# A change to a kernel

A Trainium2 kernel in raw Bass for eight cores. Each change is traced through the code before it is run; then its result is given, and at the end why.

## The inputs

From the reference program:

~~~python
D_MODEL = 1024
BATCH = 8
SEQ = 2048
DEPTH = 1
D_CONV = 1024
CONV_W = 3
N_HEADS = 16
HEAD_DIM = 64
N_KV = 4
GROUP = N_HEADS // N_KV
D_ATT = N_HEADS * HEAD_DIM
D_KV = N_KV * HEAD_DIM
CMP_LEN = 32
CMP_STRIDE = 16
CMP_HID = 128
SLC_LEN = 64
N_SEL = 8
WINDOW = 512
Q_BLOCK = 64
N_MIXERS = 2
NORM_EPS = 1e-6
SPLITS = (D_CONV, D_CONV, D_CONV, D_CONV,
          D_ATT,
          D_KV, D_KV, D_KV, D_KV, D_KV, D_KV,
          3 * N_HEADS,
          D_ATT,
          N_MIXERS * D_MODEL)
N_IN = 4 * D_CONV + 2 * D_ATT + 6 * D_KV + 3 * N_HEADS + N_MIXERS * D_MODEL
def setup_inputs(seed: int = 0) -> dict:
    key = jax.random.key(seed)
    ks = jax.random.split(key, 16)
    nrm = lambda k, shape, scale: jax.random.normal(k, shape, jnp.float32) * scale
    return {
        "x": nrm(ks[0], (BATCH, SEQ, D_MODEL), 1.0),
        "norm_w": 1.0 + nrm(ks[1], (DEPTH, D_MODEL), 0.02),
        "w_in": nrm(ks[2], (DEPTH, D_MODEL, N_IN), D_MODEL ** -0.5),
        "conv_w": nrm(ks[3], (DEPTH, CONV_W, D_CONV), CONV_W ** -0.5),
        "conv_b": nrm(ks[4], (DEPTH, D_CONV), 0.02),
        "cmp_pe_k": nrm(ks[5], (DEPTH, CMP_LEN, HEAD_DIM), 0.1),
        "cmp_pe_v": nrm(ks[6], (DEPTH, CMP_LEN, HEAD_DIM), 0.1),
        "cmp_w1_k": nrm(ks[7], (DEPTH, CMP_LEN * HEAD_DIM, CMP_HID), (CMP_LEN * HEAD_DIM) ** -0.5),
        "cmp_w2_k": nrm(ks[8], (DEPTH, CMP_HID, HEAD_DIM), CMP_HID ** -0.5),
        "cmp_w1_v": nrm(ks[9], (DEPTH, CMP_LEN * HEAD_DIM, CMP_HID), (CMP_LEN * HEAD_DIM) ** -0.5),
        "cmp_w2_v": nrm(ks[10], (DEPTH, CMP_HID, HEAD_DIM), CMP_HID ** -0.5),
        "w_proj_a": nrm(ks[11], (DEPTH, D_CONV, D_MODEL), D_CONV ** -0.5),
        "w_proj_b": nrm(ks[12], (DEPTH, D_ATT, D_MODEL), D_ATT ** -0.5),
        "w_out": nrm(ks[13], (DEPTH, D_MODEL, D_MODEL), D_MODEL ** -0.5),
        "final_norm_w": 1.0 + nrm(ks[14], (D_MODEL,), 0.02),
    }
~~~

## The kernel

This version passes the check below. Parts that the changes do not touch are left out, as marked.

~~~python
from collections import namedtuple
import ml_dtypes
import numpy as np
import concourse.bass as bass
import concourse.mybir as mybir
from concourse.bass_utils import run_bass_kernel_spmd
F32 = mybir.dt.float32
BF16 = mybir.dt.bfloat16
AF = mybir.ActivationFunctionType
ALU = mybir.AluOpType
D = 1024
T = 2048
NH = 16
NG = 4
HD = 64
N_IN = 9776
NEG = -30000.0
EPS = 1e-6
O_HA, O_B, O_C, O_ZA, O_Q = 0, 1024, 2048, 3072, 4096
O_KC, O_VC, O_KS, O_VS, O_KW, O_VW = 5120, 5376, 5632, 5888, 6144, 6400
O_GN, O_ZB, O_GM = 6656, 6704, 7728
NCMP = 127
def _bf16r(x):
    u = np.ascontiguousarray(x, dtype=np.float32).view(np.uint32).astype(np.uint64)
    r = ((u + 0x7FFF + ((u >> 16) & 1)) >> 16) << 16
    return (r & 0xFFFFFFFF).astype(np.uint32).view(np.float32)
def _consts():
    c = {}
    c["ident"] = np.eye(128, dtype=np.float32)
    k = np.arange(128)[:, None]
    t = np.arange(128)[None, :]
    c["tri"] = np.stack([np.where(k <= t, 0.0, NEG), np.where(k > t, 0.0, NEG)], 1).astype(np.float32)
    tt = np.arange(T)
    key = np.arange(T)
    alk = np.stack([np.ones(T), np.ones(T), 64.0 * (key // 64), 64.0 * (key // 64), key % 64, key % 64, 64.0 * (key // 64), key % 64]).astype(np.float32)
    E = NEG * (key[None, :] // 64 == np.arange(32)[:, None]).astype(np.float32)
# ... lines 37 to 43 left out
    c["kaug_c"] = np.tile(kc[:, :, None, :], (1, 1, NG, 1)).reshape(64, 4, NG * NCMP).astype(np.float32)
# ... lines 45 to 53 left out
        slo = _bf16r(np.float32(slopes[h] - shi).reshape(1))[0]
        slo2 = _bf16r(np.float32(np.float64(slopes[h]) - np.float64(shi) - np.float64(slo)).reshape(1))[0]
        qal[0, h], qal[1, h] = ahi, alo
        qal[2, h], qal[3, h], qal[4, h], qal[5, h] = shi, slo, shi, slo
        qal[6, h], qal[7, h] = slo2, slo2
    c["qal"] = qal
    cs = 16 * np.arange(NCMP)
    ce = cs + 31
    ss = 64 * np.arange(32)
    ov = ((cs[:, None] <= ss[None, :] + 63) & (ce[:, None] >= ss[None, :])).astype(np.float32)
    vcc = np.concatenate([np.ones((NCMP, 1), np.float32), ov], 1)
    c["vcc"] = np.tile(vcc[:, None, :], (1, NG, 1))
    cur = (tt // 64)[:, None]
    j = np.arange(32)[None, :]
    forced = (j == 0) | (j == cur) | (j == cur - 1)
    F = np.where(forced, 100.0, np.where(j <= cur, 0.0, -100.0)).astype(np.float32)
    c["fimp"] = np.ascontiguousarray(F.reshape(16, 128, 32).transpose(1, 0, 2))
    return {n: np.ascontiguousarray(a).astype(ml_dtypes.bfloat16) for n, a in c.items()}
_CONST_SHAPES = {"ident": [128, 128], "tri": [128, 2, 128], "kaug_s": [64, T], "kaug_w": [32, T],
                 "kaug_c": [64, 4, NG * NCMP], "stair": [32, T], "qal": [8, NH, T], "vcc": [NCMP, NG, 33],
                 "fimp": [128, 16, 32]}
_IN_SHAPES = {"x": [T, D], "w_in": [D, N_IN], "nw_b": [128, D], "conv_wT": [128, 8, 3], "conv_bT": [128, 8],
              "peT_k": [64, 64], "peT_v": [64, 64], "w1k": [2048, 128], "w1v": [2048, 128],
              "w2k": [128, 64], "w2v": [128, 64], "wpa": [D, D], "wpb": [D, D], "wo": [D, D], "fnw_b": [128, D]}
Step = namedtuple("Step", "n kind G g tg hl kt r i_lo i_hi first last unit c w")
Job = namedtuple("Job", "k seg kind a b i n slot")
CONV_UNITS = [0, 2, 2, 3, 0, 2, 2, 3, 0, 2, 2, 3, 1, 3, 3, 4]
O_CONV = {"h": O_HA, "c": O_C, "a": O_ZA, "b": O_B}
CONV_KINDS = "hcab"
def _plan_steps():
    segs, n, unit, c, w = {}, 0, 0, 0, 0
    def add(seg, kind, G, hl, kts):
        nonlocal n, unit, c, w
        tg = G % 4
        for kt in kts:
            r = kt - 4 * tg
            i_hi = min(3, r + 4) if kind == "w" else 3
            segs.setdefault(seg, []).append(
                Step(n, kind, G, G // 4, tg, hl, kt, r, 0 if kind == "c" else max(0, r), i_hi,
                     kt == kts[0], kt == kts[-1], unit, c, w))
            n += 1
        unit += 1
        if kind == "c":
            c += 1
        else:
            w += 1
    for hl in range(4):
        add(-1, "c", 0, hl, [0])
    for G in range(16):
        tg = G % 4
        for hl in range(4):
            add(G, "w", G, hl, list(range(max(0, 4 * tg - 4), 4 * tg + 4)))
        for hl in range(4):
            add(G, "s", G, hl, list(range(4 * tg + 4)))
            if G < 15:
                for nxt in ((0, 1), (2,), (3,), ())[hl]:
                    add(G, "c", G + 1, nxt, [0])
    return segs
def _parts(kind):
    return {"n": 1, "o": 2}.get(kind, 8)
def _plan_jobs(segs):
    by_seg = {-1: []}
    for tg in range(4):
        front = [("kc", p, tg) for p in range(4)]
        if tg < 3:
            front += [("Q", tg, 0), ("Q", tg, 1)]
        by_seg[-1] += front + [("K", 0, tg), ("V", 0, tg)]
    unit = 0
    for G in range(16):
        g, tg = G // 4, G % 4
        conv = []
        for _ in range(CONV_UNITS[G]):
            conv += [(kind, unit // 4, unit % 4) for kind in CONV_KINDS]
            unit += 1
        jobs = [("Q", G + 3, 0), ("Q", G + 3, 1)] if G + 3 < 16 else []
        jobs += conv
        if g + 1 < NG:
            jobs += [("K", g + 1, tg), ("V", g + 1, tg)]
        mid = len(jobs) // 2 if G < 15 else len(jobs)
        jobs[mid:mid] = [("z", G, 0), ("z", G, 1)]
        if G:
            jobs.insert((len(jobs) * 3) // 5, ("o", G - 1, 0))
        jobs.insert(2 if tg == 0 else 3, ("n", G, 0))
        by_seg[G] = jobs
    assert unit == 32
    out, count, quota = [], {}, []
    for seg in sorted(by_seg):
        steps = segs.get(seg, [])
        total = sum(_parts(kind) for kind, _, _ in by_seg[seg])
        given = [(total * (i + 1)) // len(steps) for i in range(len(steps))]
        if seg >= 0:
            quota += [g1 - g0 for g0, g1 in zip([0] + given, given)]
        else:
            quota += [0] * len(steps)
        done = 0
        for pos, (kind, a, b) in enumerate(by_seg[seg]):
            done += _parts(kind)
            at = -1 if seg < 0 else steps[[x >= done for x in given].index(True)].n
            n_front = len(by_seg[-1])
            k = len(out)
            slot = 2 + k % 4 if seg < 0 else 6 + (k - n_front) % 2
            out.append(Job(k, seg, kind, a, b, count.get(kind, 0), at, slot))
            count[kind] = count.get(kind, 0) + 1
    return out, quota
SEGS = _plan_steps()
STEPS = [s for seg in sorted(SEGS) for s in SEGS[seg]]
N_STEPS = len(STEPS)
JOBS, QUOTA = _plan_jobs(SEGS)
FRONT = [j for j in JOBS if j.seg < 0]
DENSE = [j for j in JOBS if j.seg >= 0]
JOB = {(j.kind, j.a, j.b): j for j in JOBS}
SEG_END = {seg: SEGS[seg][-1].n + 1 for seg in SEGS}
def build_nc():
    nc = bass.Bass("TRN2", target_bir_lowering=False)
    dr = {}
    for n, s in list(_IN_SHAPES.items()) + list(_CONST_SHAPES.items()):
        dr[n] = nc.dram_tensor(n, s, BF16 if n in _CONST_SHAPES else F32, kind="ExternalInput").ap()
    out_d = nc.dram_tensor("out", [T, D], F32, kind="ExternalOutput").ap()
    a_d = nc.dram_tensor("scr_a", [8, 128, T], BF16, kind="Internal").ap().rearrange("k p t -> p k t")
    b_d = nc.dram_tensor("scr_b", [8, 128, T], BF16, kind="Internal").ap().rearrange("k p t -> p k t")
# ... lines 174 to 177 left out
    PS = [nc.alloc_psum_tensor("psb%d" % i, [128, 512], F32) for i in range(8)]
    psbf = lambda i: PS[i][:, :].bitcast(BF16)
    total = 212000 // 32 * 32
    arena = nc.alloc_sbuf_tensor("s_arena", [128, total // 4], F32)
    base = nc.sbuf_base - total
    place = {"at": 0, "end": total}
    def ar(n, shp, dt):
        size = -(-int(np.prod(shp[1:])) * (4 if dt == F32 else 2) // 32) * 32
        t = nc.alloc_sbuf_tensor_at("s_" + n, shp, dt, offset=base + place["at"])
        place["at"] += size
        assert place["at"] <= place["end"], (n, place["at"], place["end"])
        return t
    hT = ar("hT", [128, 8, T], BF16)
    ident = ar("ident", [128, 128], BF16)
# ... lines 192 to 198 left out
    Q = ar("Q", [128, 4, T], BF16)
    at_V = place["at"]
    V2s = [ar("V2%d" % i, [128, 16, 2, 65], BF16) for i in range(2)]
# ... lines 202 to 207 left out
    tri = ar("tri", [128, 2, 128], BF16)
    gates = ar("gates", [128, 16, 48], F32)
    KC = ar("KC", [128, 4, NG * NCMP], BF16)
    VC = ar("VC", [NCMP, NG, 97], BF16)
# ... lines 212 to 253 left out
    xns = [nc.alloc_sbuf_tensor_at("s_xn%d" % i, [128, D], BF16, offset=base + at_u + 2048 * i) for i in range(4)]
    def wslot(n, off, shp):
        return nc.alloc_sbuf_tensor_at("s_" + n, shp, BF16, offset=base + off)
    at_wa = at_V + 2 * 4160
# ... lines 258 to 293 left out
    s_job = sem("dense_mm")
# ... lines 295 to 298 left out
    s_S, s_exp, s_pv, s_O = [sem(n) for n in ("scores", "exp", "pv", "O_unit")]
# ... lines 300 to 309 left out
    def wa_loads(i):
        return sum(4 if wa_blocks[m][0] == "KV" else 1 for m in range(i % 4, i + 1, 4))
    def wa_last_job(i):
        name = wa_blocks[i]
        if name == "KC":
            return JOB["kc", 1, 3]
        if name == "VC":
            return JOB["kc", 3, 3]
        kind, g = name
        return {"Q": JOB["Q", 4 * g + 3, 1], "KV": JOB["V", g, 3]}.get(kind) or JOB["z", 4 * g + 3, 1]
    def tcols(tg):
        return slice(tg * 512, (tg + 1) * 512)
    def read_out(j):
        return {"kc": (s_kce, j.i + 1), "Q": (s_q, 2 * j.i + 2), "K": (s_k, 2 * j.i + 2),
                "V": (s_v, j.i + 1), "z": (s_zs, j.i + 1), "n": (s_nq, 4 * j.i + 4), "o": (s_oT, j.i + 1),
                "h": (s_has, j.i + 1), "c": (s_u, j.i + 1), "a": (s_sz, j.i + 1), "b": (s_yb, j.i + 1)}[j.kind]
    def pe_transpose_x(tt):
        tensor.wait_ge(s_xn, tt + 1)
        if tt >= 2:
            tensor.wait_ge(s_hT, tt - 1)
        pv = psbf(tt % 2)
        for k in range(8):
            mm = tensor.transpose(pv[:, k * 128:(k + 1) * 128], xns[tt % 4][:, k * 128:(k + 1) * 128], ident[:, :])
        mm.then_inc(s_xT, 1)
    def pe_dense(jobs, ring):
        for pos, j in enumerate(jobs):
            bank = PS[j.slot]
            if pos >= ring:
                tensor.wait_ge(*read_out(jobs[pos - ring]))
                if jobs[pos - ring].kind == "kc":
                    tensor.wait_ge(s_kco, jobs[pos - ring].i + 1)
            elif j.seg == 0 and pos < 2:
                tensor.wait_ge(s_gat, 2)
            if j.kind in ("kc", "Q", "K"):
                if j.kind == "kc":
                    (slot, _), c0, tg = wa_at[("KC", "VC")[j.a // 2]], 128 * (j.a % 2), j.b
                    tensor.wait_ge(l_wa[slot], 16)
                elif j.kind == "Q":
                    (slot, _), c0, tg = wa_at["Q", j.a // 4], 128 * j.b, j.a % 4
                    tensor.wait_ge(l_wa[slot], 16 * wa_loads(wa_blocks.index(("Q", j.a // 4))))
                else:
                    (slot, _), c0, tg = wa_at["KV", j.a], 0, j.b
                    tensor.wait_ge(l_wa[slot], 16 * wa_loads(wa_blocks.index(("KV", j.a))))
                for k in range(8):
                    mm = tensor.matmul(bank[:, :], wa[slot][:, k, c0:c0 + 128], hT[:, k, tcols(tg)], start=(k == 0), stop=(k == 7))
                    if k == 7:
                        mm.then_inc(s_job, 1)
                    yield
            elif j.kind == "V":
                slot = wa_at["KV", j.a][0]
                for i in range(4):
                    t0 = j.b * 512 + i * 128
                    for k in range(8):
                        mm = tensor.matmul(bank[:, 128 * i:128 * (i + 1)], hT[:, k, t0:t0 + 128], wa[slot][:, k, 128:256],
                                           start=(k == 0), stop=(k == 7))
                        if i == 3 and k == 7:
                            mm.then_inc(s_job, 1)
                        if k % 4 == 3:
                            yield
            elif j.kind == "z":
                slot = wa_at["Z", j.a // 4][0]
                tensor.wait_ge(l_wa[slot], 16 * wa_loads(wa_blocks.index(("Z", j.a // 4))))
                for i in range(2):
                    t0 = (j.a % 4) * 512 + j.b * 256 + i * 128
                    for k in range(8):
                        mm = tensor.matmul(bank[:, 256 * i:256 * (i + 1)], hT[:, k, t0:t0 + 128], wa[slot][:, k, :],
                                           start=(k == 0), stop=(k == 7))
                        if i == 1 and k == 7:
                            mm.then_inc(s_job, 1)
                        if k % 2 == 1:
                            yield
            elif j.kind == "n":
                tensor.wait_ge(s_sel, j.a + 1)
                for i in range(4):
                    mm = tensor.transpose(psbf(j.slot)[0:32, i * 128:(i + 1) * 128], negws[j.a % 2][:, i, :], ident[:, :])
                mm.then_inc(s_job, 1)
                yield
            elif j.kind == "o":
                for i in range(4):
                    tensor.wait_ge(s_ob, 4 * j.a + i + 1)
                    for c in range(2):
                        mm = tensor.transpose(psbf(j.slot)[:, c * 512 + i * 128:c * 512 + (i + 1) * 128],
                                              obts[i][:, c * 128:(c + 1) * 128], ident[:, :])
                    if i == 3:
                        mm.then_inc(s_job, 1)
                    if i % 2 == 1:
                        yield
            else:
                s = 4 * (j.a % 2) + CONV_KINDS.index(j.kind)
                tensor.wait_ge(l_wc[s], 16 * (j.a // 2 + 1))
                for k in range(8):
                    mm = tensor.matmul(bank[:, :], wc[s][:, k, :], hT[:, k, tcols(j.b)], start=(k == 0), stop=(k == 7))
                    if k == 7:
                        mm.then_inc(s_job, 1)
                    yield
    def pe_front():
        tensor.wait_ge(l_id, 16)
        for tt in range(4):
            pe_transpose_x(tt)
        dense = pe_dense(FRONT, 4)
        for tg in range(4):
            n_jobs = len([j for j in FRONT if j.b == tg and j.kind != "Q" or j.a == tg and j.kind == "Q"])
            tensor.wait_ge(s_hT, 4 * tg + 4)
            for q in range(4):
                for _ in range(8 * (n_jobs * (q + 1) // 4 - n_jobs * q // 4)):
                    next(dense)
                if tg < 3:
                    pe_transpose_x(4 * tg + 4 + q)
            if tg == 0:
                tensor.wait_ge(l_gn, 16)
# ... lines 420 to 424 left out
    def pe_compress():
# ... lines 426 to 430 left out
        tensor.wait_ge(s_v, 4)
        for which, (w1, pe_) in enumerate(((w1k, pek), (w1v, pev))):
            for p in range(32):
                mm = tensor.matmul(PS[4 + which][:, 0:2], w1[:, p, :], pe_[:, 2 * p:2 * p + 2], start=(p == 0), stop=(p == 31))
            mm.then_inc(s_pb, 1)
        def second(e):
            tensor.wait_ge(s_hid, e + 1)
            if e >= 2:
                tensor.wait_ge(s_kcv, e - 1)
            if e % 2 == 0:
                tensor.matmul(PS[2][0:64, 0:NCMP], w2k[:, :], hids[0][:, 0:NCMP], start=True, stop=True).then_inc(s_c2, 1)
            else:
                tensor.matmul(PS[3][0:NCMP, 0:64], hids[1][:, 0:NCMP], w2v[:, :], start=True, stop=True).then_inc(s_c2, 1)
        for e in range(8):
            src, w1 = ((kcTs, w1k), (vcTs, w1v))[e % 2]
            for p in range(32):
                mm = tensor.matmul(PS[e % 2][:, 0:NCMP], w1[:, p, :], src[e // 2][:, p:p + 16 * (NCMP - 1) + 1:16],
                                   start=(p == 0), stop=(p == 31))
            mm.then_inc(s_cm, 1)
            if e:
                second(e - 1)
        second(7)
    def pe_scores(s):
        bank, q0 = PS[s.n % 3], s.tg * 512
        if s.kind == "c":
            m = 32 * s.tg + 31
            mm = tensor.matmul(bank[0:m, :], KC[:, s.tg, s.g * NCMP:s.g * NCMP + m], Q[:, s.hl, q0:q0 + 512], start=True, stop=True)
        else:
            if s.kind == "s" and s.first:
                tensor.wait_ge(s_nq, 4 * s.G + s.hl + 1)
            c0, c1 = s.i_lo * 128, (s.i_hi + 1) * 128
            up = s.r >= 0
            lo = s.kind == "w" and 0 <= s.r + 4 <= 3
            K, rows = (KSs[s.g % 2], 128) if s.kind == "s" else (KWs[s.g % 2], 96)
            mm = tensor.matmul(bank[:, c0:c1], K[0:rows, s.kt * 128:(s.kt + 1) * 128], Q[0:rows, s.hl, q0 + c0:q0 + c1],
                               start=True, stop=not (up or lo))
            if up:
                mm = tensor.matmul(bank[:, s.r * 128:(s.r + 1) * 128], ident[:, :], tri[:, 0, :], start=False, stop=True)
            if lo:
                mm = tensor.matmul(bank[:, (s.r + 4) * 128:(s.r + 5) * 128], ident[:, :], tri[:, 1, :], start=False, stop=True)
        mm.then_inc(s_S, 1)
    def pe_pv(s):
        tensor.wait_ge(s_exp, s.n + 1)
        P, acc = Pbs[s.n % 4], PS[3 + s.unit % 3]
        if s.first and s.unit >= 3:
            old = [o for o in STEPS if o.unit == s.unit - 3 and o.last][0]
            if old.kind == "c":
                tensor.wait_ge(s_ci, old.c + 1)
            else:
                tensor.wait_ge(s_O, old.w + 1)
        if s.kind == "c":
            m = 32 * s.tg + 31
            for i in range(4):
                mm = tensor.matmul(acc[:, i * 97:(i + 1) * 97], P[0:m, i * 128:(i + 1) * 128], VC[0:m, s.g, :], start=True, stop=True)
        else:
            vb = 0 if s.kind == "s" else 1
            for i in range(s.i_lo, s.i_hi + 1):
                mm = tensor.matmul(acc[:, i * 65:(i + 1) * 65], P[:, i * 128:(i + 1) * 128], V2s[s.g % 2][:, s.kt, vb, :],
                                   start=(s.first and i == s.i_lo), stop=(s.kt == 4 * s.tg + i), skip_group_check=True)
        mm.then_inc(s_pv, 1)
    def pe_attention():
        tensor.wait_ge(s_kcv, 8)
        tensor.wait_ge(l_kcvc, 16 * 2)
        tensor.wait_ge(l_cst, 16 * 4)
        tensor.wait_ge(l_aug, 16 * 4)
        tensor.wait_ge(s_zero, 4)
        tensor.wait_ge(s_pbe, 2)
        tensor.wait_ge(s_q, 12)
        tensor.wait_ge(l_q[0], 16 * 2)
        dense = pe_dense(DENSE, 2)
        for s in STEPS:
            if s.G < 15 and s.kind == "w" and s.first and s.hl == 0:
                tensor.wait_ge(l_q[(s.G + 1) % 4], 16 * 2 * ((s.G + 1) // 4 + 1))
                tensor.wait_ge(s_q, 4 * (s.G + 2))
            if s.kind == "w" and s.first and s.hl == 0 and s.tg == 0:
                tensor.wait_ge(s_k, 8 * (s.g + 1))
                tensor.wait_ge(s_v, 4 * (s.g + 1))
            pe_scores(s)
            for _ in range(QUOTA[s.n]):
                next(dense)
            if s.n >= 2:
                pe_pv(STEPS[s.n - 2])
        pe_pv(STEPS[-2])
        pe_pv(STEPS[-1])
    def pe_out(tt, banks):
        tensor.wait_ge(s_mix, 8 * (tt // 4 + 1))
        if tt == 0:
            tensor.wait_ge(l_wo, 16 * 2)
        if 1 <= tt <= 12:
            tensor.wait_ge(s_xadd, 2 * tt)
        for hf in range(2):
            for k in range(8):
                mm = tensor.matmul(PS[banks[hf]][:, :], mixs[(tt // 4) % 2][:, k, (tt % 4) * 128:(tt % 4 + 1) * 128], wos[hf][:, k, :],
                                   start=(k == 0), stop=(k == 7))
        mm.then_inc(s_po, 1)
    def pe_tail():
        tensor.wait_ge(s_exp, N_STEPS)
        tensor.wait_ge(s_O, 128)
        for j in DENSE[-2:]:
            tensor.wait_ge(*read_out(j))
        it = 0
        for tg in range(4):
            for c in range(8):
                for q, (blk, evac) in enumerate(((0, s_sg0), (2, s_m), (1, s_sg1), (3, s_mb))):
                    m = 4 * it + q
                    if m >= 6:
                        tensor.wait_ge((s_sg0, s_m, s_sg1, s_mb)[(m - 6) % 4], (m - 6) // 4 + 1)
                    if tg == 0 and c % 2 == 0:
                        tensor.wait_ge(l_wt[4 * (c // 2) + blk], 16)
                    if c == 0 and q == 1:
                        tensor.wait_ge(l_a[tg % 2], 16 * (tg // 2 + 1))
                    if c == 0 and q == 3:
                        tensor.wait_ge(l_b[tg % 2], 16 * (tg // 2 + 1))
                    for k in range(8):
# ... lines 545 to 548 left out
                it += 1
                if tg == 0 and c == 3:
                    tensor.wait_ge(s_oT, 15)
                    for i in range(4):
                        tensor.wait_ge(s_ob, 60 + i + 1)
                        for cc in range(2):
                            mm = tensor.transpose(psbf(6)[:, cc * 512 + i * 128:cc * 512 + (i + 1) * 128],
                                                  obts[i][:, cc * 128:(cc + 1) * 128], ident[:, :])
                    mm.then_inc(s_job, 1)
                    tensor.wait_ge(s_oT, 16)
                if tg and c % 2 == 1:
                    pe_out(4 * (tg - 1) + c // 2, (6, 7))
        tensor.wait_ge(s_mix, 32)
        for i, banks in enumerate(((6, 7), (0, 1), (2, 3), (4, 5))):
            pe_out(12 + i, banks)
    def act_square(tt):
        scalar.wait_ge(l_x[tt % 4], 16 * (tt // 4 + 1))
        scalar.activation(junk[:, :], xts[tt % 4][:, :], AF.Square, scale=1.0 / 32, accum_out=stat[:, tt:tt + 1]).then_inc(s_ms, 1)
        scalar.wait_ge(s_ms, tt + 1)
        scalar.activation(stat[:, 16 + tt:17 + tt], stat[:, tt:tt + 1], AF.Sqrt, bias=EPS).then_inc(s_rt, 1)
    def act_hT(tt):
        if tt + 3 < 16:
            act_square(tt + 3)
        scalar.wait_ge(s_xT, tt + 1)
        scalar.copy(hT[:, :, tt * 128:(tt + 1) * 128], psbf(tt % 2).rearrange("p (k t) -> p k t", k=8)).then_inc(s_hT, 1)
    def act_job(j):
        if j.kind in ("K", "V", "n", "o", "c", "b"):
            return
        scalar.wait_ge(s_job, j.k + 1)
        if j.kind == "kc":
            dst = (kcTs, vcTs)[j.a // 2][2 * (j.a % 2) + 1]
            scalar.copy(dst[:, tcols(j.b)], PS[j.slot][64:128, :]).then_inc(s_kco, 1)
        elif j.kind == "Q":
            for h in range(2):
                scalar.activation(Q[0:64, 2 * j.b + h, tcols(j.a % 4)], PS[j.slot][64 * h:64 * h + 64, :], AF.Copy, scale=0.125).then_inc(s_q, 1)
        elif j.kind == "z":
            if j.i >= 2:
                scalar.wait_ge(s_zs, j.i - 1)
            scalar.activation(zth[j.i % 2][:, :], PS[j.slot][:, :], AF.Tanh, scale=0.5).then_inc(s_zt, 1)
        elif j.kind == "h":
            if j.i >= 2:
                scalar.wait_ge(s_u, j.i - 1)
            scalar.copy(has[j.i % 2][:, :], PS[j.slot][:, :]).then_inc(s_has, 1)
        elif j.kind == "a":
            if j.i >= 2:
                scalar.wait_ge(s_oa, j.i - 1)
            scalar.activation(sz[j.i % 2][:, :], PS[j.slot][:, :], AF.Tanh, scale=0.5).then_inc(s_st, 1)
    def front_jobs(tg):
        return [j for j in FRONT if (j.a if j.kind == "Q" else j.b) == tg]
    def act_front():
        for tt in range(3):
# ... lines 600 to 602 left out
        for tg in range(4):
            jobs = front_jobs(tg)
            for q in range(4):
                for j in jobs[len(jobs) * q // 4:len(jobs) * (q + 1) // 4]:
                    act_job(j)
                if tg < 3:
                    act_hT(4 * tg + 4 + q)
        for hf in range(2):
            scalar.wait_ge(s_gn, 8 * hf + 8)
            scalar.activation(gates[:, 8 * hf:8 * hf + 8, :], PS[6 + hf][:, 0:384].rearrange("p (t c) -> p t c", t=8),
                              AF.Sigmoid).then_inc(s_gat, 1)
    def act_compress():
        for which in range(2):
            scalar.wait_ge(s_pb, which + 1)
            scalar.copy(stat[:, 48 + which:49 + which], PS[4 + which][:, 0:1]).then_inc(s_pbe, 1)
        scalar.wait_ge(s_pbe, 2)
        for e in range(8):
            scalar.wait_ge(s_cm, e + 1)
            if e >= 2:
                scalar.wait_ge(s_c2, e - 1)
            scalar.activation(hids[e % 2][:, 0:NCMP], PS[e % 2][:, 0:NCMP], AF.Silu, bias=stat[:, 48 + e % 2:49 + e % 2]).then_inc(s_hid, 1)
    def act_attention():
        pos = 0
        for s in STEPS:
            scalar.wait_ge(s_S, s.n + 1)
            P, bank = Pbs[s.n % 4], PS[s.n % 3]
            if s.kind == "c":
                m = 32 * s.tg + 31
                scalar.activation(P[0:m, :], bank[0:m, :], AF.Exp).then_inc(s_exp, 1)
            else:
                c0, c1 = s.i_lo * 128, (s.i_hi + 1) * 128
                scalar.activation(P[:, c0:c1], bank[:, c0:c1], AF.Exp).then_inc(s_exp, 1)
            while pos < len(DENSE) and DENSE[pos].n < s.n:
                act_job(DENSE[pos])
                pos += 1
        for j in DENSE[pos:]:
            act_job(j)
    def act_tail():
        scalar.wait_ge(s_oa, 32)
        scalar.wait_ge(s_zs, 32)
        def mean_square(tt):
            scalar.wait_ge(s_xadd, 2 * tt + 2)
            scalar.activation(junk2[:, :], xr[tt % 3][:, :], AF.Square, scale=1.0 / 32, accum_out=stat[:, 50 + tt:51 + tt]).then_inc(s_fs, 1)
            scalar.wait_ge(s_fs, tt + 1)
            scalar.activation(stat[:, 70 + tt:71 + tt], stat[:, 50 + tt:51 + tt], AF.Sqrt, bias=EPS).then_inc(s_fq, 1)
        it = 0
        for tg in range(4):
            for c in range(8):
                p = it % 2
                scalar.wait_ge(s_pt, 4 * it + 1)
                if it >= 2:
                    scalar.wait_ge(s_mix, it - 1)
                scalar.activation(sgs[p][0][:, :], PS[(4 * it) % 6][:, :], AF.Sigmoid).then_inc(s_sg0, 1)
                scalar.wait_ge(s_pt, 4 * it + 3)
                scalar.activation(sgs[p][1][:, :], PS[(4 * it + 2) % 6][:, :], AF.Sigmoid).then_inc(s_sg1, 1)
                it += 1
                if tg and c % 2 == 0 and (tg > 1 or c):
                    mean_square(4 * (tg - 1) + c // 2 - 1)
        for tt in range(11, 16):
            mean_square(tt)
    def dve_xn(tt):
        vector.wait_ge(s_rt, tt + 1)
        vector.reciprocal(stat[:, 32 + tt:33 + tt], stat[:, 16 + tt:17 + tt]).then_inc(s_rs, 1)
        vector.wait_ge(s_rs, tt + 1)
        if tt >= 4:
            vector.wait_ge(s_xT, tt - 3)
        vector.scalar_tensor_tensor(out=xns[tt % 4][:, :], in0=xts[tt % 4][:, :], scalar=stat[:, 32 + tt:33 + tt],
                                    in1=nwb[:, :], op0=ALU.mult, op1=ALU.mult).then_inc(s_xn, 1)
    def dve_job(j):
        if j.kind == "Q":
            return
        if j.kind == "z":
            vector.wait_ge(s_zt, j.i + 1)
            if j.a >= 2:
                vector.wait_ge(s_ob, 4 * (j.a - 1))
            vector.scalar_tensor_tensor(out=zsil[j.a % 2][:, 2 * j.b:2 * j.b + 2, :], in0=zth[j.i % 2].rearrange("p (i c) -> p i c", i=2),
                                        scalar=1.0, in1=PS[j.slot][:, :].rearrange("p (i c) -> p i c", i=2),
                                        op0=ALU.add, op1=ALU.mult).then_inc(s_zs, 1)
            return
        if j.kind == "h":
            return
        if j.kind == "a":
            vector.wait_ge(s_st, j.i + 1)
            vector.scalar_tensor_tensor(out=sz[j.i % 2][:, :], in0=sz[j.i % 2][:, :], scalar=1.0, in1=PS[j.slot][:, :],
                                        op0=ALU.add, op1=ALU.mult).then_inc(s_sz, 1)
            return
        vector.wait_ge(s_job, j.k + 1)
        if j.kind == "kc":
            dst = (kcTs, vcTs)[j.a // 2][2 * (j.a % 2)]
            vector.tensor_copy(dst[:, tcols(j.b)], PS[j.slot][0:64, :]).then_inc(s_kce, 1)
        elif j.kind == "K":
            vector.tensor_copy(KSs[j.a % 2][0:64, tcols(j.b)], PS[j.slot][0:64, :]).then_inc(s_k, 1)
            vector.tensor_copy(KWs[j.a % 2][0:64, tcols(j.b)], PS[j.slot][64:128, :]).then_inc(s_k, 1)
        elif j.kind == "V":
            vector.tensor_copy(V2s[j.a % 2][:, 4 * j.b:4 * j.b + 4, :, 0:64],
                               PS[j.slot][:, :].rearrange("p (i b d) -> p i b d", i=4, b=2)).then_inc(s_v, 1)
        elif j.kind == "n":
            for hl in range(4):
                vector.tensor_copy(Q[96:128, hl, tcols(j.a % 4)], psbf(j.slot)[0:32, 0:512]).then_inc(s_nq, 1)
        elif j.kind == "o":
            dve_obt(j.a, j.slot)
        elif j.kind == "c":
            o, ct, p = 2 + j.b * 512, j.a, j.i % 2
            vector.wait_ge(s_has, j.i + 1)
            vector.tensor_tensor(u[:, o:o + 512], PS[j.slot][:, :], has[p][:, :], op=ALU.mult).then_inc(s_u, 1)
            vector.wait_ge(s_u, j.i + 1)
            if j.i >= 2:
                vector.wait_ge(s_oa, j.i - 1)
            vector.tensor_scalar(y[p][:, :], u[:, o:o + 512], cwT[:, ct, 2:3], cbT[:, ct:ct + 1], op0=ALU.mult, op1=ALU.add).then_inc(s_y0, 1)
            vector.wait_ge(s_y0, j.i + 1)
            vector.scalar_tensor_tensor(out=y[p][:, :], in0=u[:, o - 1:o + 511], scalar=cwT[:, ct, 1:2], in1=y[p][:, :],
                                        op0=ALU.mult, op1=ALU.add).then_inc(s_y1, 1)
            vector.wait_ge(s_y1, j.i + 1)
            vector.scalar_tensor_tensor(out=y[p][:, :], in0=u[:, o - 2:o + 510], scalar=cwT[:, ct, 0:1], in1=y[p][:, :],
                                        op0=ALU.mult, op1=ALU.add).then_inc(s_y2, 1)
        elif j.kind == "b":
            p = j.i % 2
            vector.wait_ge(s_y2, j.i + 1)
            vector.tensor_tensor(y[p][:, :], PS[j.slot][:, :], y[p][:, :], op=ALU.mult).then_inc(s_yb, 1)
            vector.wait_ge(s_yb, j.i + 1)
            vector.wait_ge(s_sz, j.i + 1)
            if j.i >= 3:
                vector.wait_ge(t_a[j.i % 3], 16 * (j.i // 3))
            vector.tensor_tensor(oas[j.i % 3][:, :], y[p][:, :], sz[p][:, :], op=ALU.mult).then_inc(s_oa, 1)
    def dve_obt(G, slot):
        if G >= 2:
            vector.wait_ge(t_b[G % 2], 16 * (G // 2))
        vector.tensor_copy(obs[G % 2][:, :, :], psbf(slot).rearrange("p (j t) -> p j t", j=2)).then_inc(s_oT, 1)
# ... lines 731 to 736 left out
        for tg in range(4):
# ... lines 738 to 749 left out
    def dve_compress():
        vector.wait_ge(l_kcvc, 16 * 2)
        for g in range(NG):
            vector.wait_ge(s_c2, 2 * g + 1)
            vector.tensor_copy(KC[0:64, :, g * NCMP:(g + 1) * NCMP],
                               PS[2][0:64, 0:NCMP].unsqueeze(1).to_broadcast([64, 4, NCMP])).then_inc(s_kcv, 1)
            vector.wait_ge(s_c2, 2 * g + 2)
            vector.tensor_copy(VC[:, g, 0:64], PS[3][0:NCMP, 0:64]).then_inc(s_kcv, 1)
    def dve_cmp(s):
        c, acc = s.c, PS[3 + s.unit % 3][:, 0:388].rearrange("p (i c) -> p i c", i=4)
        vector.wait_ge(s_pv, s.n + 1)
        if s.G >= 2:
            vector.wait_ge(s_pr, 4 * (s.G - 1))
        vector.tensor_copy(O_sts[s.G % 2][:, 0, :, s.hl, :], acc[:, :, 0:65]).then_inc(s_oc, 1)
        vector.tensor_scalar(rsc[:, 0:4], acc[:, :, 64], 1e-30, None, op0=ALU.max).then_inc(s_r1, 1)
        vector.wait_ge(s_r1, c + 1)
        vector.reciprocal(rsc[:, 4:8], rsc[:, 0:4]).then_inc(s_r2, 1)
        vector.wait_ge(s_r2, c + 1)
        share = rsc[:, 4:8].unsqueeze(2).to_broadcast([128, 4, 32])
        dst = impacc if s.hl == 0 else impt
        vector.tensor_tensor(dst[:, :, :], acc[:, :, 65:97], share, op=ALU.mult).then_inc(s_ci, 1)
        if s.hl:
            vector.wait_ge(s_ci, c + 1)
            if s.hl > 1:
                vector.wait_ge(s_im, 3 * s.G + s.hl - 1)
            vector.tensor_tensor(impacc[:, :, :], impacc[:, :, :], impt[:, :, :], op=ALU.add).then_inc(s_im, 1)
        if s.hl == 3:
            vector.wait_ge(s_im, 3 * s.G + 3)
            vector.tensor_tensor(impm[:, :, :], impacc[:, :, :], fimp[:, 4 * s.tg:4 * s.tg + 4, :], op=ALU.add).then_inc(s_impm, 1)
            vector.wait_ge(s_impm, s.G + 1)
            for i in range(4):
                vector.max(top8[:, i, :], impm[:, i, :]).then_inc(s_top, 1)
            vector.wait_ge(s_top, 4 * s.G + 4)
            vector.tensor_tensor(negws[s.G % 2][:, :, :], impm[:, :, :], top8[:, :, 7:8].to_broadcast([128, 4, 32]),
                                 op=ALU.is_lt).then_inc(s_sel, 1)
    def dve_unit(s):
        vector.wait_ge(s_pv, s.n + 1)
        if s.G >= 2:
            vector.wait_ge(s_pr, 4 * (s.G - 1))
        O_st = O_sts[s.G % 2]
        vector.tensor_copy(O_st[:, 1 if s.kind == "s" else 2, :, s.hl, :],
                           PS[3 + s.unit % 3][:, 0:260].rearrange("p (i c) -> p i c", i=4)).then_inc(s_O, 1)
        if s.kind == "s" and s.hl == 3:
            vector.wait_ge(s_O, s.w + 1)
            vector.wait_ge(s_oc, 4 * s.G + 4)
            vector.tensor_scalar(coef[:, :, :, :], O_st[:, :, :, :, 64], 1e-30, None, op0=ALU.max).then_inc(s_cf1, 1)
            vector.wait_ge(s_cf1, s.G + 1)
            if s.G:
                vector.wait_ge(s_pr, 4 * s.G)
            vector.reciprocal(coef2[:, :, :, :], coef[:, :, :, :]).then_inc(s_cf2, 1)
            vector.wait_ge(s_cf2, s.G + 1)
            vector.tensor_tensor(coef2[:, :, :, :], coef2[:, :, :, :],
                                 gates[:, 4 * s.tg:4 * s.tg + 4, 12 * s.g:12 * s.g + 12].rearrange("p i (h b) -> p b i h", b=3),
                                 op=ALU.mult).then_inc(s_cf3, 1)
    def dve_attention():
        vector.memset(u[:, 0:2], 0.0).then_inc(s_cw, 1)
        vector.wait_ge(s_cw, 4)
        pos = 0
        for n in range(2, N_STEPS + 2):
            while pos < len(DENSE) and DENSE[pos].n <= n - 2:
                dve_job(DENSE[pos])
                pos += 1
            s = STEPS[n - 2]
            if s.kind == "c":
                dve_cmp(s)
            elif s.last:
                dve_unit(s)
        for j in DENSE[pos:]:
            dve_job(j)
    def dve_residual(tt):
        banks = (6, 7) if tt < 13 else (2 * (tt - 13), 2 * (tt - 13) + 1)
        vector.wait_ge(s_po, tt + 1)
        vector.wait_ge(l_xr[tt % 3], 16 * (tt // 3 + 1))
        for hf in range(2):
            cols = slice(hf * 512, (hf + 1) * 512)
            vector.tensor_tensor(xr[tt % 3][:, cols], PS[banks[hf]][:, :], xr[tt % 3][:, cols], op=ALU.add).then_inc(s_xadd, 1)
    def dve_final(tt):
        vector.wait_ge(s_fq, tt + 1)
        vector.reciprocal(stat[:, 90 + tt:91 + tt], stat[:, 70 + tt:71 + tt]).then_inc(s_fr, 1)
        vector.wait_ge(s_fr, tt + 1)
        vector.wait_ge(s_xadd, 2 * tt + 2)
        if tt >= 2:
            vector.wait_ge(t_out[tt % 2], 16 * (tt // 2))
        vector.scalar_tensor_tensor(out=os_[tt % 2][:, :], in0=xr[tt % 3][:, :], scalar=stat[:, 90 + tt:91 + tt], in1=fnw[:, :],
                                    op0=ALU.mult, op1=ALU.mult).then_inc(s_fo, 1)
    def dve_tail():
        vector.wait_ge(l_fnw, 16)
        it = 0
        for tg in range(4):
            for c in range(8):
# ... lines 840 to 849 left out
                vector.wait_ge(s_mb, it + 1)
                if it >= 16 and c == 0:
                    vector.wait_ge(s_po, 4 * (tg - 1))
                vector.tensor_tensor(mixs[tg % 2][:, c, :], ms[p][:, :], sgs[p][1][:, :], op=ALU.add).then_inc(s_mix, 1)
                it += 1
                if tg == 0 and c == 3:
                    vector.wait_ge(s_job, len(JOBS) + 1)
                    dve_obt(15, 6)
                if tg and c % 2 == 0 and (tg > 1 or c):
                    dve_final(4 * (tg - 1) + c // 2 - 2) if 4 * (tg - 1) + c // 2 >= 2 else None
                    dve_residual(4 * (tg - 1) + c // 2 - 1)
        for tt in range(11, 16):
# ... lines 862 to 864 left out
    def load_wa(i):
        name = wa_blocks[i]
        if i >= 4:
            gpsimd.wait_ge(s_job, wa_last_job(i - 4).k + 1)
        if name in ("KC", "VC"):
            off = O_KC if name == "KC" else O_VC
            gpsimd.dma_start(out=wa[i % 4][:, :, :], in_=wv["w_in"][:, :, off:off + 256]).then_inc(l_wa[i % 4], 16)
        elif name[0] == "KV":
            for q, off in enumerate((O_KS, O_KW, O_VS, O_VW)):
                off += 64 * name[1]
                gpsimd.dma_start(out=wa[i % 4][:, :, 64 * q:64 * q + 64], in_=wv["w_in"][:, :, off:off + 64]).then_inc(l_wa[i % 4], 16)
        else:
            off = (O_Q if name[0] == "Q" else O_ZB) + 256 * name[1]
            gpsimd.dma_start(out=wa[i % 4][:, :, :], in_=wv["w_in"][:, :, off:off + 256]).then_inc(l_wa[i % 4], 16)
    def load_conv(ct):
        for i, kind in enumerate(CONV_KINDS):
            s = 4 * (ct % 2) + i
            if ct >= 2:
                gpsimd.wait_ge(s_job, JOB[kind, ct - 2, 3].k + 1)
            off = O_CONV[kind] + 128 * ct
            gpsimd.dma_start(out=wc[s][:, :, :], in_=wv["w_in"][:, :, off:off + 128]).then_inc(l_wc[s], 16)
    def load_tail(i):
        cp, kind = i // 4, i % 4
        src, off = (("w_in", O_GM), ("w_in", O_GM + D), ("wpa", 0), ("wpb", 0))[kind]
        gpsimd.dma_start(out=wt[i][:, :, :], in_=wv[src][:, :, off + 256 * cp:off + 256 * cp + 256]).then_inc(l_wt[i], 16)
    def pool_front():
        load_wa(0)
# ... lines 892 to 908 left out
    def pool_combine(G):
        O_st, tg = O_sts[G % 2], G % 4
        gpsimd.wait_ge(s_cf3, G + 1)
        for i in range(4):
# ... lines 913 to 920 left out
            gpsimd.tensor_tensor(o4[:, :], prod[:, 0, :, :].rearrange("p h d -> p (h d)"),
                                 prod[:, 1, :, :].rearrange("p h d -> p (h d)"), op=ALU.add).then_inc(s_o1, 1)
            gpsimd.wait_ge(s_o1, n + 1)
            gpsimd.tensor_tensor(o4[:, :], o4[:, :], prod[:, 2, :, :].rearrange("p h d -> p (h d)"), op=ALU.add).then_inc(s_o2, 1)
            gpsimd.wait_ge(s_o2, n + 1)
            gpsimd.wait_ge(s_zs, 2 * G + i // 2 + 1)
            if G:
                gpsimd.wait_ge(s_job, JOB["o", G - 1, 0].k + 1)
            gpsimd.tensor_tensor(obts[i][:, :], o4[:, :], zsil[G % 2][:, i, :], op=ALU.mult).then_inc(s_ob, 1)
    def pool_attention():
        for G in range(16):
# ... lines 932 to 948 left out
            if G == 13:
                gpsimd.wait_ge(s_job, JOB["Q", 15, 1].k + 1)
                load_tail(5)
        gpsimd.wait_ge(s_job, JOB["z", 15, 1].k + 1)
        gpsimd.wait_ge(s_y2, 32)
        for i in range(6, 13):
# ... lines 955 to 963 left out
    def sp_qaug(G):
        s = G % 4
        if G >= 4:
            sync.wait_ge(s_S, SEG_END[G - 4])
        sync.dma_start(out=Q[96:128, :, tcols(s)], in_=dr["stair"][:, tcols(s)].unsqueeze(1).to_broadcast([32, 4, 512])).then_inc(l_q[s], 16)
        sync.dma_start(out=Q[64:72, :, tcols(s)], in_=dr["qal"][:, 4 * (G // 4):4 * (G // 4) + 4, tcols(s)]).then_inc(l_q[s], 16)
    def sp_front():
        def load_x(tt):
            if tt >= 4:
                sync.wait_ge(s_xn, tt - 3)
            sync.dma_start(out=xts[tt % 4][:, :], in_=xv[tt]).then_inc(l_x[tt % 4], 16)
        sync.dma_start(out=ident[:, :], in_=dr["ident"]).then_inc(l_id, 16)
        load_x(0)
        sync.dma_start(out=nwb[:, :], in_=dr["nw_b"]).then_inc(l_nw, 16)
        for tt in range(1, 5):
            load_x(tt)
        sync.dma_start(out=tri[:, :, :], in_=dr["tri"]).then_inc(l_cst, 16)
        sync.dma_start(out=fimp[:, :, :], in_=dr["fimp"]).then_inc(l_cst, 16)
        sync.dma_start(out=cwT[:, :, :], in_=dr["conv_wT"]).then_inc(l_cst, 16)
# ... lines 983 to 991 left out
        for G in range(3):
            sp_qaug(G)
    def sp_attention():
        for G in range(16):
            if G + 3 < 16:
                sp_qaug(G + 3)
            for j in DENSE:
                if j.seg == G and j.kind == "b":
                    sync.wait_ge(s_oa, j.i + 1)
                    sync.dma_start(out=a_d[:, j.a, tcols(j.b)], in_=oas[j.i % 3][:, :]).then_inc(t_a[j.i % 3], 16)
                elif j.seg == G and j.kind == "o":
                    sp_store_b(j.a)
    def sp_store_b(G):
        sync.wait_ge(s_oT, G + 1)
        sync.dma_start(out=b_d[:, 2 * (G // 4):2 * (G // 4) + 2, tcols(G % 4)], in_=obs[G % 2][:, :, :]).then_inc(t_b[G % 2], 16)
    def sp_load_b(tg):
        sync.wait_ge(t_b[tg % 2], 16 * (6 + tg // 2 + 1))
        if tg >= 2:
            sync.wait_ge(s_pt, 32 * (tg - 1))
        sync.dma_start(out=tbs[tg % 2][:, :, :], in_=b_d[:, :, tcols(tg)]).then_inc(l_b[tg % 2], 16)
    def sp_load_a(tg):
        for i in range(3):
            sync.wait_ge(t_a[i], 16 * len(range(i, 32, 3)))
        if tg >= 2:
            sync.wait_ge(s_pt, 32 * (tg - 1))
        sync.dma_start(out=tas[tg % 2][:, :, :], in_=a_d[:, :, tcols(tg)]).then_inc(l_a[tg % 2], 16)
    def sp_tail():
        def load_x(tt):
            if tt >= 3:
                sync.wait_ge(s_fo, tt - 2)
            sync.dma_start(out=xr[tt % 3][:, :], in_=xv[tt]).then_inc(l_xr[tt % 3], 16)
        def store(tt):
            sync.wait_ge(s_fo, tt + 1)
            sync.dma_start(out=ov[tt], in_=os_[tt % 2][:, :]).then_inc(t_out[tt % 2], 16)
# ... lines 1026 to 1055 left out
_NC_CACHE = {}
# ... lines 1057 to 1088 left out
~~~

## The check

Each version is built for the chip and then run in the instruction-level simulator with its race detector on. The run must end, and the outputs must be finite and agree with the reference within bounds. A version can fail by a data race, a semaphore race, a deadlock, NaN or inf, wrong values, a read of memory that it has not written, or a refusal by the build. The simulator fills memory that was never written with NaN and refuses most reads of bytes that still belong to an earlier tile.

## Change 1, to the kernel above

~~~diff
--- before.py
+++ after.py
@@ -75,22 +75,25 @@
 _IN_SHAPES = {"x": [T, D], "w_in": [D, N_IN], "nw_b": [128, D], "conv_wT": [128, 8, 3], "conv_bT": [128, 8],
               "peT_k": [64, 64], "peT_v": [64, 64], "w1k": [2048, 128], "w1v": [2048, 128],
               "w2k": [128, 64], "w2v": [128, 64], "wpa": [D, D], "wpb": [D, D], "wo": [D, D], "fnw_b": [128, D]}
-Step = namedtuple("Step", "n kind G g tg hl kt r i_lo i_hi first last unit c w")
+Step = namedtuple("Step", "n kind G g tg hl pieces width first last unit c w")
+Piece = namedtuple("Piece", "kt r lo hi off")
 Job = namedtuple("Job", "k seg kind a b i n slot")
 CONV_UNITS = [0, 2, 2, 3, 0, 2, 2, 3, 0, 2, 2, 3, 1, 3, 3, 4]
 O_CONV = {"h": O_HA, "c": O_C, "a": O_ZA, "b": O_B}
 CONV_KINDS = "hcab"
 def _plan_steps():
     segs, n, unit, c, w = {}, 0, 0, 0, 0
-    def add(seg, kind, G, hl, kts):
+    def add(seg, kind, G, hl, banks):
         nonlocal n, unit, c, w
         tg = G % 4
-        for kt in kts:
-            r = kt - 4 * tg
-            i_hi = min(3, r + 4) if kind == "w" else 3
+        for pos, rs in enumerate(banks):
+            pieces, off = [], 0
+            for r in rs:
+                lo, hi = (0, 3) if kind == "c" else (max(0, r), min(3, r + 4) if kind == "w" else 3)
+                pieces.append(Piece(4 * tg + r, r, lo, hi, off))
+                off += 128 * (hi - lo + 1)
             segs.setdefault(seg, []).append(
-                Step(n, kind, G, G // 4, tg, hl, kt, r, 0 if kind == "c" else max(0, r), i_hi,
-                     kt == kts[0], kt == kts[-1], unit, c, w))
+                Step(n, kind, G, G // 4, tg, hl, tuple(pieces), off, pos == 0, pos == len(banks) - 1, unit, c, w))
             n += 1
         unit += 1
         if kind == "c":
@@ -98,19 +101,19 @@
         else:
             w += 1
     for hl in range(4):
-        add(-1, "c", 0, hl, [0])
+        add(-1, "c", 0, hl, [(0,)])
     for G in range(16):
         tg = G % 4
         for hl in range(4):
-            add(G, "w", G, hl, list(range(max(0, 4 * tg - 4), 4 * tg + 4)))
+            add(G, "w", G, hl, [(-1,), (0,), (-4, 1), (-3, 2), (-2, 3)] if tg else [(0,), (1, 3), (2,)])
         for hl in range(4):
-            add(G, "s", G, hl, list(range(4 * tg + 4)))
+            add(G, "s", G, hl, [(r,) for r in range(-4 * tg, 1)] + [(1, 3), (2,)])
             if G < 15:
                 for nxt in ((0, 1), (2,), (3,), ())[hl]:
-                    add(G, "c", G + 1, nxt, [0])
+                    add(G, "c", G + 1, nxt, [(0,)])
     return segs
 def _parts(kind):
-    return {"n": 1, "o": 2}.get(kind, 8)
+    return 4 if kind == "n" else 8
 def _plan_jobs(segs):
     by_seg = {-1: []}
     for tg in range(4):
@@ -382,17 +385,17 @@
                 tensor.wait_ge(s_sel, j.a + 1)
                 for i in range(4):
                     mm = tensor.transpose(psbf(j.slot)[0:32, i * 128:(i + 1) * 128], negws[j.a % 2][:, i, :], ident[:, :])
-                mm.then_inc(s_job, 1)
-                yield
+                    if i == 3:
+                        mm.then_inc(s_job, 1)
+                    yield
             elif j.kind == "o":
                 for i in range(4):
                     tensor.wait_ge(s_ob, 4 * j.a + i + 1)
                     for c in range(2):
                         mm = tensor.transpose(psbf(j.slot)[:, c * 512 + i * 128:c * 512 + (i + 1) * 128],
                                               obts[i][:, c * 128:(c + 1) * 128], ident[:, :])
-                    if i == 3:
-                        mm.then_inc(s_job, 1)
-                    if i % 2 == 1:
+                        if i == 3 and c == 1:
+                            mm.then_inc(s_job, 1)
                         yield
             else:
                 s = 4 * (j.a % 2) + CONV_KINDS.index(j.kind)
@@ -458,16 +461,17 @@
         else:
             if s.kind == "s" and s.first:
                 tensor.wait_ge(s_nq, 4 * s.G + s.hl + 1)
-            c0, c1 = s.i_lo * 128, (s.i_hi + 1) * 128
-            up = s.r >= 0
-            lo = s.kind == "w" and 0 <= s.r + 4 <= 3
             K, rows = (KSs[s.g % 2], 128) if s.kind == "s" else (KWs[s.g % 2], 96)
-            mm = tensor.matmul(bank[:, c0:c1], K[0:rows, s.kt * 128:(s.kt + 1) * 128], Q[0:rows, s.hl, q0 + c0:q0 + c1],
-                               start=True, stop=not (up or lo))
-            if up:
-                mm = tensor.matmul(bank[:, s.r * 128:(s.r + 1) * 128], ident[:, :], tri[:, 0, :], start=False, stop=True)
-            if lo:
-                mm = tensor.matmul(bank[:, (s.r + 4) * 128:(s.r + 5) * 128], ident[:, :], tri[:, 1, :], start=False, stop=True)
+            for p in s.pieces:
+                up = p.r >= 0
+                lo = s.kind == "w" and 0 <= p.r + 4 <= 3
+                c1 = p.off + 128 * (p.hi - p.lo + 1)
+                mm = tensor.matmul(bank[:, p.off:c1], K[0:rows, p.kt * 128:(p.kt + 1) * 128],
+                                   Q[0:rows, s.hl, q0 + 128 * p.lo:q0 + 128 * (p.hi + 1)], start=True, stop=not (up or lo))
+                if up:
+                    mm = tensor.matmul(bank[:, p.off:p.off + 128], ident[:, :], tri[:, 0, :], start=False, stop=True)
+                if lo:
+                    mm = tensor.matmul(bank[:, c1 - 128:c1], ident[:, :], tri[:, 1, :], start=False, stop=True)
         mm.then_inc(s_S, 1)
     def pe_pv(s):
         tensor.wait_ge(s_exp, s.n + 1)
@@ -484,9 +488,11 @@
                 mm = tensor.matmul(acc[:, i * 97:(i + 1) * 97], P[0:m, i * 128:(i + 1) * 128], VC[0:m, s.g, :], start=True, stop=True)
         else:
             vb = 0 if s.kind == "s" else 1
-            for i in range(s.i_lo, s.i_hi + 1):
-                mm = tensor.matmul(acc[:, i * 65:(i + 1) * 65], P[:, i * 128:(i + 1) * 128], V2s[s.g % 2][:, s.kt, vb, :],
-                                   start=(s.first and i == s.i_lo), stop=(s.kt == 4 * s.tg + i), skip_group_check=True)
+            for p in s.pieces:
+                for i in range(p.lo, p.hi + 1):
+                    at = p.off + 128 * (i - p.lo)
+                    mm = tensor.matmul(acc[:, i * 65:(i + 1) * 65], P[:, at:at + 128], V2s[s.g % 2][:, p.kt, vb, :],
+                                       start=(s.first and p.off == 0 and i == p.lo), stop=(s.last and i == p.hi), skip_group_check=True)
         mm.then_inc(s_pv, 1)
     def pe_attention():
         tensor.wait_ge(s_kcv, 8)
@@ -630,8 +636,7 @@
                 m = 32 * s.tg + 31
                 scalar.activation(P[0:m, :], bank[0:m, :], AF.Exp).then_inc(s_exp, 1)
             else:
-                c0, c1 = s.i_lo * 128, (s.i_hi + 1) * 128
-                scalar.activation(P[:, c0:c1], bank[:, c0:c1], AF.Exp).then_inc(s_exp, 1)
+                scalar.activation(P[:, 0:s.width], bank[:, 0:s.width], AF.Exp).then_inc(s_exp, 1)
             while pos < len(DENSE) and DENSE[pos].n < s.n:
                 act_job(DENSE[pos])
                 pos += 1
@@ -806,7 +811,7 @@
         vector.wait_ge(s_cw, 4)
         pos = 0
         for n in range(2, N_STEPS + 2):
-            while pos < len(DENSE) and DENSE[pos].n <= n - 2:
+            while pos < len(DENSE) and DENSE[pos].n <= n - 1:
                 dve_job(DENSE[pos])
                 pos += 1
             s = STEPS[n - 2]
~~~

### Trace

1. The diff in order.
   - `Step` loses `kt r i_lo i_hi` and gains `pieces width`; `Piece` is new.
   - `_plan_steps` packs several key tiles into one score bank.
   - `_parts` becomes 4 for "n" and 8 otherwise.
   - `pe_dense` yields 4 times for "n" and 8 times for "o".
   - `pe_scores` writes pieces at `p.off` in `PS[s.n % 3]`.
   - `pe_pv` reads `P[:, at:at + 128]` with new `start` and `stop`.
   - `act_attention` exponentiates `0:s.width`.
   - `dve_attention` takes dense jobs up to `n - 1` instead of `n - 2`.

2. Piece geometry.
   - For "w" with tg>0, (-1,) has lo 0, hi 3, width 512, and (0,) is 512.
   - (-4, 1) is 128+384, (-3, 2) is 256+256, and (-2, 3) is 384+128, each 512.
   - For tg=0, (0,) is 512, (1, 3) is 384+128 and (2,) is 256. The "s" tail is the same.
   - `kt = 4 * tg + r` runs from 4tg-4 for "w" with tg>0, and from 0 for "w" with tg=0 and for "s", so no index is negative. Every tile of the old ranges appears once.
   - No piece passes column 512, so both bank and P bounds hold.

3. Masks. For r>=0, `lo = r`, so the diagonal block is the first and lies at `p.off`. For -4<=r<=-1 in "w", `hi = r+4`, so the window edge is the last block, `c1 - 128`. These are the same blocks as before. "up" and "lo" cannot both hold.

4. Does a second `start=True` in one score bank destroy the first piece? The Trainium skill's PSUM page says first_mm clears written bits over the bank, not data, and that a group may be broken if it is still open. Each piece issues its main matmul and its mask add before the next piece starts, so the first piece needs no more accumulation. After piece 2's start, its own columns have bits set, so its mask adds. Matmuls finish in program order. The first piece survives.

5. PV accumulation. `start=(s.first and p.off == 0 and i == p.lo)`: the first step of each unit is (-1,), (0,) or (-4tg,), all covering i=0..3. The i=0 matmul clears the bank, and i=1..3 find clear bits and overwrite. Every later step adds. The source is `at = p.off + 128 * (i - p.lo)`: in (-2, 3), i=3 of piece 3 reads P at 384, which is where scores put it.

6. `stop=(s.last and i == p.hi)` leaves some columns without a stop of their own: after (2,), only i=3 has it. The PSUM page states that last_mm has no effect on the data. The calls carry `skip_group_check=True`, and the last matmul of every unit does have stop. No value depends on it.

7. Readers of P and banks. Exp covers `0:width`, all of it written by the pieces. For "c", the piece (0,) has lo 0, hi 3, and code there uses `0:m` as before. Score bank n%3 is rewritten at n after `pe_pv(n-3)`, which waited `s_exp` n-2. P n%4 is rewritten after scores n, which follow PV n-4 on the PE. Reuse is ordered.

8. Generator counts. "n" has 4 yields, "o" 4x2=8, "V" 4x2, "z" 2x4, others 8: equal to `_parts`. QUOTA sums to the same total, so `next(dense)` does not run out. The increments stay on the last transpose of each.

9. Quotas. Seg 0: 28 steps (12 w, 12 s, 4 c), 52 parts. Seg 1: 52 steps, 124 parts. Seg 3: 84 steps, 156 parts. Seg 12: 28 steps, 76 parts. Seg 15: 80 steps, 156 parts. The maximum per step is 3, so no two jobs end in one step.

10. Does "s" scoring deadlock on `s_nq`? At first "s" step S0 the PE has issued PV to S0-3; DVE reaches jobs with n<=S0-1 before it can block at evacuating S0-2. Seg 0: "n" ends at part 20 of 52, index 10 against S0=12. Seg 4: 20 of 60, index 9. Seg 12: index 7. Seg 1: 28 of 124, index 11 against 20. Segs 2 and 3: index 15 against 20. Seg 15: index 14. All are early enough. For G>=1, `s_sel` for "n" comes from c units in the previous segment, followed by at least three "s" steps; for G=0 it comes from the c units of segment -1, followed by "w" steps. Closed.

11. Ring of two: job k waits for job k-2's reading out. With "n" (4 parts) between and quota 3, k starts at iteration t >= n(k-2)+1. PV to t-3 is issued by then, and DVE takes job k-2 before the evacuation of step n(k-2)-1, so it needs only PV up to n(k-2)-2. This just fits with the moved cutoff. In seg 13 the order is h, c, a, n: "a" needs ACT after exp a.n+1, whose scores precede the dense part in iteration a.n+1. Closed.

12. Does the earlier cutoff make DVE wait on ACT in a ring? Before evacuating step s, DVE may take a "z" or "a" with n=s+1; ACT takes it after exp s+2. Scores s+2 need PV s-1 and the dense of s+1. PV s-1 may need the unit three back, whose last step is below s and already evacuated. The dense of s+1 may need read_out of k-1, with n<=s: DVE has passed it, or ACT does it after exp s+1, already scored. `s_nq` and `s_v` at s+2 rest on jobs no later than s+1. No cycle.

13. End of seg 3: V ends at the last step L. The PE waits `s_v` before scores L+1 with PV issued to L-2; DVE takes V at loop step L-1, before its evacuation. Closed.

14. Hazards of earlier DVE work: every job still waits `s_job` or an ACT count that follows it. "V" writes the buffer not being read, and "n" writes Q rows 96:128 while "w" reads 0:96. Acc reuse still waits `s_ci` or `s_O`. `SEG_END` is recomputed, so `sp_qaug` follows.

15. `pool_attention` is partly left out. Its visible waits are on jobs, and the order of jobs is unchanged; the positions of c units within a segment move somewhat earlier (index 35 of 84 in seg 3). The printed lines show no cycle there.

16. The riskiest new access is two started pieces in one score bank, closed by each piece finishing its mask add before the next start. Second is the tight ring around "n", closed by the `n - 1` cutoff. A pass is forecast, with the unseen Pool waits and the thinner stops as residue.

Verdict before the run: it passes the check (chance of passing: 82 in 100).

### Result

The version passed the check. It also gave the right result on a Trainium2 chip.

## Why change 1 passed

A near version deadlocked:

~~~text
DeadlockException: Deadlock detected!
simulate(): machine quiescent with 5 timeline(s) still parked — deadlock:
  Core 0: PE waits for DVE, DVE waits for PE.
  Core 0: PE is stuck at I-1908 (EventSemaphore, just before kernel.py:404): zsil (Sem176) is 3 and must be >= 4. DVE I-15198 (TensorScalarPtr, kernel.py:683) would add 1, but comes 11 instructions after I-15187, where DVE is stuck; 28 more instructions would add to it.
  Core 0: DVE is stuck at I-15187 (EventSemaphore, just before kernel.py:768): pv (Sem196) is 60 and must be >= 61. PE I-1916 (Matmult, kernel.py:488) would add 1, but comes 8 instructions after I-1908, where PE is stuck; 867 more instructions would add to it.
[cut]
~~~

From that version to this one:

~~~diff
--- before.py
+++ after.py
@@ -114,5 +114,5 @@
     return segs
 def _parts(kind):
-    return {"n": 1, "o": 2}.get(kind, 8)
+    return 4 if kind == "n" else 8
 def _plan_jobs(segs):
     by_seg = {-1: []}
@@ -386,6 +386,7 @@
                 for i in range(4):
                     mm = tensor.transpose(psbf(j.slot)[0:32, i * 128:(i + 1) * 128], negws[j.a % 2][:, i, :], ident[:, :])
-                mm.then_inc(s_job, 1)
-                yield
+                    if i == 3:
+                        mm.then_inc(s_job, 1)
+                    yield
             elif j.kind == "o":
                 for i in range(4):
@@ -394,7 +395,6 @@
                         mm = tensor.transpose(psbf(j.slot)[:, c * 512 + i * 128:c * 512 + (i + 1) * 128],
                                               obts[i][:, c * 128:(c + 1) * 128], ident[:, :])
-                    if i == 3:
-                        mm.then_inc(s_job, 1)
-                    if i % 2 == 1:
+                        if i == 3 and c == 1:
+                            mm.then_inc(s_job, 1)
                         yield
             else:
@@ -812,5 +812,5 @@
         pos = 0
         for n in range(2, N_STEPS + 2):
-            while pos < len(DENSE) and DENSE[pos].n <= n - 2:
+            while pos < len(DENSE) and DENSE[pos].n <= n - 1:
                 dve_job(DENSE[pos])
                 pos += 1
~~~

The place most easily broken is the two-slot dense ring: `tensor.wait_ge(*read_out(jobs[pos - ring]))` holds the PE inside a step's quota, before `pe_pv(STEPS[s.n - 2])`, while DVE evacuates in step order. The code decides the case: the job being waited for must be read out before DVE blocks on a PV that the PE has not issued.

The near run names the pair. In segment 1 (steps 32 to 83) it had 115 parts. The second z job of G=1 ended at part 65, step 61. With "o" at 2 parts, step 62's quota reached part 68, the first of the following h, which waits `s_zs` >= 4. PV had been issued only to step 59. DVE, with cutoff `n - 2`, had to evacuate step 60, a "c" step needing `s_pv` 61, before it could take the step-61 job.

Now the segment has 124 parts: z ends at part 68, step 60, and h starts at part 77, step 64, with PV already issued to step 61. `DENSE[pos].n <= n - 1` also lets DVE take a step-61 job before evacuating step 60. By this count either change alone would break this particular cycle; no run of either alone is shown.

The trace in hindsight. Step 11 decided it: with 4 parts for "n" and a quota of at most 3, the later job starts no earlier than step n(k-2)+1. PV is then issued to n(k-2)-2, exactly what the `n - 1` cutoff needs. Step 9's quotas support it and recount correctly, and step 12 shows that the earlier cutoff adds no cycle through ACT.



Step 15 rested on left-out lines of `pool_attention`, and step 16 kept those waits and the thinner stops as doubts. The passing run settles both for the simulator, and the correct chip result found no harm from either on the chip.

To carry over. When score steps are merged so that more dense work falls in each, recount for every short job whether the ring's next wait can come before the consumer engine reaches the job waited for, given which PVs are already issued.
